# A change to a kernel

A Trainium2 kernel in raw Bass. Each change is traced through the code before it is run; then its result is given, and at the end why.

## The inputs

From the reference program:

~~~python
D_MODEL = 1024
BATCH = 1
SEQ = 128
DEPTH = 2
DEC_BATCH = 1
DEC_SEQ = 512
PAST_LEN = 128
GRID_W = 64
RMS_EPS = 1e-6
LN_EPS = 1e-5
N_MOD = 6
N_BRANCH = 3
RW_HEADS = 8
RW_HEAD_DIM = 64
RW_WIDTH = RW_HEADS * RW_HEAD_DIM
RW_LORA_W = 64
RW_LORA_A = 64
RW_LORA_G = 128
RW_GN_EPS = 64e-5
RW_SIZES = (RW_WIDTH, RW_WIDTH, RW_WIDTH, RW_LORA_W, RW_LORA_W, RW_LORA_A, RW_LORA_A, RW_LORA_G)
RW_COLS = sum(RW_SIZES)
CONV_WIDTH = 512
CONV_KERNEL = 31
ATT_HEADS = 8
ATT_KV_HEADS = 2
ATT_GROUP = ATT_HEADS // ATT_KV_HEADS
HEAD_DIM = 64
ROT_HALF = HEAD_DIM // 2
ROPE_THETA = 10000.0
Q_BLOCK = 128
PEER_HEADS = 8
PEER_N_KEYS = 128
PEER_N_EXPERTS = PEER_N_KEYS * PEER_N_KEYS
PEER_KEY_DIM = 128
PEER_HALF = PEER_KEY_DIM // 2
PEER_TOPK = 16
PEER_CHUNK = 128
IN_SIZES = (RW_COLS, 2 * CONV_WIDTH, ATT_HEADS * HEAD_DIM, ATT_KV_HEADS * HEAD_DIM, ATT_KV_HEADS * HEAD_DIM, N_BRANCH * D_MODEL)
IN_COLS = sum(IN_SIZES)
~~~

The reference program's inputs, by name, type and shape:

~~~text
x_prompt: float32 [1, 128, 1024]
x_sample: float32 [1, 512, 1024]
c: float32 [1, 1024]
cache_k: float32 [1, 2, 128, 2, 64]
cache_v: float32 [1, 2, 128, 2, 64]
state_wkv: float32 [1, 2, 2, 8, 64, 64]
c_ctx: float32 [1024]
w_mod: float32 [2, 1024, 6144]
b_mod: float32 [2, 6144]
w_in: float32 [2, 1024, 6784]
shift_mu_prev: float32 [2, 1920]
shift_mu_next: float32 [2, 1920]
rw_w0: float32 [2, 2, 512]
rw_w2: float32 [2, 2, 64, 512]
rw_a0: float32 [2, 2, 512]
rw_a2: float32 [2, 2, 64, 512]
rw_g2: float32 [2, 128, 512]
rw_k_k: float32 [2, 512]
rw_k_a: float32 [2, 512]
rw_r_k: float32 [2, 512]
rw_gn_w: float32 [2, 512]
rw_gn_b: float32 [2, 512]
w_out_rwkv: float32 [2, 512, 1024]
conv_w: float32 [2, 31, 512]
conv_b: float32 [2, 512]
conv_ln_w: float32 [2, 512]
conv_ln_b: float32 [2, 512]
w_out_conv: float32 [2, 512, 1024]
q_norm: float32 [2, 64]
k_norm: float32 [2, 64]
w_out_attn: float32 [2, 512, 1024]
w_o: float32 [2, 1024, 1024]
peer_wq: float32 [2, 1024, 1024]
peer_keys: float32 [2, 8, 2, 128, 64]
peer_u: float32 [2, 16384, 1024]
peer_v: float32 [2, 16384, 1024]
~~~

## The kernel

This version passes the check below. Parts that the changes do not touch are left out, as marked.

~~~python
from contextlib import ExitStack
import numpy as np
import concourse.bass as bass
from concourse import mybir
F32 = mybir.dt.float32
U32 = mybir.dt.uint32
ALU = mybir.AluOpType
ACT = mybir.ActivationFunctionType
AX = mybir.AxisListType.X
ds = bass.ds
P = 128
D = 1024
KD = D // P
DEPTH = 2
CTX, LAT = 128, 512
NTOK = CTX + LAT
TILES = NTOK // P
NMOD = 6
W = 512
HD = 64
HEADS = 8
PAIRS = HEADS // 2
RW_COLS = 1920
COL_LORA, COL_CONV, COL_Q, COL_KV, COL_GATE = 1536, 1920, 2944, 3456, 3712
IN_COLS = 6784
TAPS = 31
# ... lines 27 to 32 stand in the diff
RMS_EPS, LN_EPS, GN_EPS, KK_EPS = 1e-6, 1e-5, 64e-5, 1e-12
DECAY_SCALE = -float(np.exp(-0.5))
CORE_ROWS = P + 2
GROUPS = ((0, CTX), (CTX, LAT))
LORA_PAD = (1, CTX + 2)
LORA_W = NTOK + 3
CONV_PAD = (HALF_TAPS, CTX + 2 * HALF_TAPS)
CONV_W = NTOK + 3 * HALF_TAPS
CONV_SPAN = CONV_W - 2 * HALF_TAPS
# ... lines 42 to 44 left out
        self.dram = dram
class Steps:
    def __init__(self, engine, semaphore, base=0):
        self.engine, self.semaphore, self.base, self.n = engine, semaphore, base, 0
    def mark(self, instruction):
        self.n += 1
        instruction.then_inc(self.semaphore, 1)
    def step(self, instruction):
        self.mark(instruction)
        self.engine.wait_ge(self.semaphore, self.base + self.n)
    def wait_all(self):
        self.engine.wait_ge(self.semaphore, self.base + self.n)
# ... lines 57 to 59 left out
    def after(self, name, turn=0):
# ... lines 61 to 67 left out
def stage_semaphores(nc, stack):
# ... lines 69 to 71 left out
    banks = [[stack.enter_context(nc.semaphore(f"bank{b}_{k}"))
              for k in range(max(len(names) for (_, names), own in zip(STAGES, turn) if own == b))] for b in range(max(turn) + 1)]
    stages = {name: dict(zip(names, banks[own])) for (name, names), own in zip(STAGES, turn)}
    for name, names in OUTER_STAGES:
        stages[name] = {n: stack.enter_context(nc.semaphore(f"{name}_{n}")) for n in names}
    return stages
def clear(engine, before):
    engine.dma_reset()
    for semaphore in before.values():
        engine.sem_clear(semaphore)
# ... lines 82 to 107 left out
        last = nc.tensor.matmul(t.bank[4 + q % 2][rows, 0:MOD_HALF], t.ones[0:1, 0:2], bias[q % n][0:1, half * MOD_HALF:(half + 1) * MOD_HALF],
                                start=False, stop=True)
# ... lines 110 to 128 left out
        last = nc.scalar.copy(rows[q % 2][at, :], t.bank[4 + q % 2][at, 0:MOD_HALF])
# ... lines 130 to 145 left out
def begin_stage(nc, t, s, before, layer):
    chunks = (0, 2, 1, 3)
    with ExitStack() as mem:
        def sbuf(name, *shape):
            return mem.enter_context(nc.sbuf_tensor("begin_" + name, [P, *shape], F32))
        weights = [t.inputs_ahead[:, 0:KD * 512].rearrange("p (k n) -> p k n", k=KD), sbuf("weights", KD, 512), t.in_weights[1]]
# ... lines 152 to 157 left out
        turned = t.bank[0:4]
# ... lines 159 to 253 left out
def project_stage(nc, t, s, before, layer):
    BANKS = 6
    with ExitStack() as mem:
        def sbuf(name, *shape):
            return mem.enter_context(nc.sbuf_tensor("conv_" + name, [P, *shape], F32))
        weights = t.in_weights
# ... lines 260 to 264 left out
        conv_a, gate = t.y_rw, t.y_attn
# ... lines 266 to 437 left out
def qk_stage(nc, t, s, before, layer):
    with ExitStack() as mem:
        def sbuf(name, *shape):
            return mem.enter_context(nc.sbuf_tensor("qk_" + name, [P, *shape], F32))
# ... lines 442 to 445 left out
        keys = sbuf("keys", TILES + 1, 2, P)
# ... lines 447 to 472 left out
        def _(act):
# ... lines 474 to 476 left out
            for b in range(2):
                act.wait_ge(s["gate_product"], b + 1)
                nc.scalar.copy(gate_rows[:, b, CTX:NTOK], gate_banks[b][:, :]).then_inc(s["gate_emptied"], 1)
            for i in range(TILES + 1):
                act.wait_ge(s["turned"], i + 1)
                nc.scalar.copy(t.keys[:, :, i * P:(i + 1) * P],
                               t.bank[i % 2][:, 0:2 * P].rearrange("p (v n) -> p v n", v=2)).then_inc(s["copied"], 1)
                if i < TILES:
                    act.wait_ge(s["q_turned"], i + 1)
                    nc.scalar.copy(t.q_turned[:, :, i * P:(i + 1) * P], t.bank[2 + i % 2].rearrange("p (j n) -> p j n", j=PAIRS)).then_inc(s["q_copied"], 1)
                if i == 0:
                    act.wait_ge(s["gate_product"], 3)
                    nc.scalar.copy(gate_rows[:, 0:2, 0:CTX], gate_bank[:, 0:2 * P].rearrange("p (b n) -> p b n", b=2)).then_inc(s["gate_emptied"], 1)
            act.wait_ge(s["copied"], TILES + 1)
            act.wait_ge(s["q_copied"], TILES)
            act.wait_ge(s["gate_emptied"], 3)
        @block.tensor
        def _(pe):
            pe.wait_ge(s["gate_first"], 16)
            for b in range(2):
# ... lines 497 to 499 left out
                last.then_inc(s["gate_product"], 1)
# ... lines 501 to 504 left out
            last.then_inc(s["gate_product"], 1)
            for i in range(TILES + 1):
# ... lines 507 to 511 left out
                last.then_inc(s["turned"], 1)
                if i < TILES:
# ... lines 514 to 517 left out
                    last.then_inc(s["q_turned"], 1)
        @block.vector
        def _(dve):
# ... lines 521 to 534 left out
            for i in range(TILES + 1):
# ... lines 536 to 545 left out
                if i < TILES:
                    nc.vector.tensor_copy(keys[:, i, 0, :], t.qkv[:, i, 512:640]).then_inc(s["keys_ready"], 1)
# ... lines 548 to 550 left out
                for v in range(2):
                    nc.vector.tensor_copy(keys[:, i, 1, v * HD:(v + 1) * HD], own[:, (1 - v) * HD:(2 - v) * HD]).then_inc(s["keys_ready"], 1)
            dve.wait_ge(s["keys_ready"], 3 * TILES + 2)
QK = ("gate_first", "gate_loaded", "gate_product", "gate_emptied", "gate_stored", "q_turned", "q_copied", "loaded", "cache_loaded", "stored", "squared", "root", "turned", "copied", "keys_ready", "vector_steps")
def attention_stage(nc, t, s, before, layer):
    scale = HD ** -0.5
    NK = 5 * P
    ROUNDS = TILES * PAIRS
# ... lines 559 to 561 left out
    for r, (i, p) in enumerate(rounds):
        ahead = r + 1 < ROUNDS
# ... lines 564 to 571 left out
    with ExitStack() as mem:
        def sbuf(name, *shape):
            return mem.enter_context(nc.sbuf_tensor("attention_" + name, [P, *shape], F32))
# ... lines 575 to 580 left out
        gate_stored = (s["gate_stored0"], s["gate_stored1"])
# ... lines 582 to 587 left out
        def gate_part(i, h):
            first = 2 * (i + 1)
            if h < 6:
                b = first + h // 3
                return [(gate_bank[:, 0:LAT], b % GATE_PLACES, k, GROUPS[1]) for k in range(KD)[h % 3 * 3:h % 3 * 3 + 3]]
            return [(gate_bank[:, (h - 6) * P:(h - 5) * P], (first + h - 6) % GATE_PLACES, k, GROUPS[0]) for k in range(KD)]
        @block.sync
        def _(sp):
            sp.dma_start(mu_lora[:, :, :], t.dram["mu_lora"][layer, :, :, :]).then_inc(s["mu_loaded"], 16)
# ... lines 597 to 608 stand in the diff
        def _(pool):
            clear(pool, before)
        @block.tensor
        def _(pe):
            def scores(r):
# ... lines 614 to 616 left out
                for lo, hi in ((0, 512), (512, NK)) if i else ((0, P),):
                    for e in range(2):
                        rows, v = slice(e * HD, e * HD + HD), 0 if p // 2 == e else 1
                        at = P if i else 0
                        last = nc.tensor.matmul(scores_of[e][:, lo:hi], t.q_turned[rows, p, i * P:(i + 1) * P], t.keys[rows, v, at + lo:at + hi],
# ... lines 622 to 630 left out
            def gates(r, e):
                i, p = rounds[r]
                h = 2 * p + e
                if i == TILES - 1 and h == 0:
                    pe.wait_ge(s["gate_loaded"], 16)
                if h in (0, 3, 6):
                    pe.wait_ge(s["gate_emptied"], 3 * i + h // 3)
                for out, place, k, (lo, m) in gate_part(i, h):
                    last = nc.tensor.matmul(out, t.gate_weights[:, place, k, :], t.h[:, k, lo:lo + m], start=(k == 0), stop=(k == KD - 1))
                if h in GATE_HEADS:
                    last.then_inc(s["gate_product"], 1)
# ... lines 642 to 665 left out
        def _(dve):
# ... lines 667 to 686 left out
            def copy_turned(r, e):
                n = 4 * P if rounds[r][0] else P
                dve.wait_ge(s["tensor"], TENSOR.after(f"turned{r}_{e}"))
                nc.vector.tensor_copy(probs_turned[e][:, 0:n], turned_banks[e][:, 0:n]).then_inc(s["vector"], 1)
            def copy_y(i):
                dve.wait_ge(s["tensor"], TENSOR.after(f"mixed{(i + 1) * PAIRS - 1}"))
                nc.vector.tensor_copy(t.y_attn[:, :, i * P:(i + 1) * P], mixed_bank[:, :].rearrange("p (j n) -> p j n", j=PAIRS)).then_inc(s["vector"], 1)
            shifted = Steps(dve, s["lora_shifted"])
# ... lines 695 to 702 left out
            dve.wait_ge(s["mu_loaded"], 16)
# ... lines 704 to 718 left out
        def _(act):
            def empty_gates(i, n):
                act.wait_ge(s["gate_product"], 3 * i + n + 1)
                if n == 0 and i >= 2:
                    act.wait_ge(gate_stored[(i + 1) % 2], 16 * (i // 2))
                slot = (i + 1) % 2 * 2
                if n < 2:
                    nc.scalar.copy(gate_rows[:, slot + n, CTX:NTOK], gate_bank[:, 0:LAT]).then_inc(s["gate_emptied"], 1)
                else:
                    nc.scalar.copy(gate_rows[:, slot:slot + 2, 0:CTX], gate_bank[:, 0:2 * P].rearrange("p (b n) -> p b n", b=2)
                                   ).then_inc(s["gate_emptied"], 1)
# ... lines 730 to 737 left out
            for r, (i, p) in enumerate(rounds):
                for e in range(2):
                    if i:
                        act.wait_ge(s["tensor"], TENSOR.after(f"turned{r}_{e}"))
                        nc.scalar.copy(probs_turned[e][:, 4 * P:NK], turned_last[e]).then_inc(s["scalar"], 1)
                    if e == 1 and r + 1 < ROUNDS:
                        for ahead in range(2):
                            exponentials(r + 1, ahead)
# ... lines 746 to 752 stand in the diff
    VECTOR = Marks("own", "from_prev", "from_next", "shift_sum", "z", "kk", "rk", "rk_row", "kk_sum", "kk_eps", "a0", "a1", "w0", "w1",
                   "rk_sum", "bonus", "kk_inverse", "kk_done", *[f"{n}{d}" for d in range(2) for n in ("removal", "factor", "key")])
    SCALAR = Marks("kk_square", "kk_root", "a0", "a1", "gate", "decay_sigmoid0", "decay_sigmoid1", "decay0", "decay1")
    W0, A0, K_K, K_A, R_K = 0, 2, 4, 5, 6
    with ExitStack() as mem:
        def sbuf(name, *shape):
            return mem.enter_context(nc.sbuf_tensor("rw_in_" + name, [P, *shape], F32))
        rows, mu = sbuf("rows", 7, W), t.mu
        mu_own = sbuf("mu_own", 3 * W)
        w2, a2, g2 = sbuf("w2", W), sbuf("a2", W), sbuf("g2", W)
        lora = t.lora_mixed
        cur, prev, following = sbuf("cur", 3 * W), sbuf("prev", 3 * W), sbuf("next", 3 * W)
        z = sbuf("z", 4, W)
        extra = sbuf("extra", 2, W)
        per = [sbuf(f"direction{d}", 3, W) for d in range(2)]
# ... lines 768 to 776 stand in the diff
        stores = (s["z_stored"], s["extra_stored"], s["per0_stored"], s["per1_stored"])
        @block.sync
        def _(sp):
# ... lines 780 to 782 left out
            def store(i):
                at = ds(i * P, P)
                sp.wait_ge(s["vector"], VECTOR.after("kk_done", i))
                sp.sem_inc(s["loads_allowed"], 1)
                sp.dma_start(t.dram["rw_scratch"][at, 0:4, :], z[:, :, :]).then_inc(stores[0], 16)
                for d in range(2):
                    sp.wait_ge(s["vector"], VECTOR.after(f"key{d}", i))
                    sp.sem_inc(s["loads_allowed"], 1)
                    sp.wait_ge(s["scalar"], SCALAR.after(f"decay{d}", i))
                    sp.sem_inc(s["loads_allowed"], 1)
                    sp.dma_start(t.dram["rw_scratch"][at, 6 + 3 * d:9 + 3 * d, :], per[d][:, :, :]).then_inc(stores[2 + d], 16)
                sp.wait_ge(s["scalar"], SCALAR.after("gate", i))
                sp.sem_inc(s["loads_allowed"], 1)
# ... lines 796 to 800 left out
            with sp.Fori(1, TILES) as i:
                sp.wait_ge(s["vector"], VECTOR.after("z", i - 1))
                sp.sem_inc(s["loads_allowed"], 1)
                load(i)
# ... lines 805 to 833 stand in the diff
                    for k in range(KD):
                        last = nc.tensor.matmul(out[:, 0:m], gate_weights[b % 2][:, k, :], t.h[:, k, lo:lo + m], start=(k == 0), stop=(k == KD - 1))
                last.then_inc(s["gate_product"], 1)
            def products(i):
                pe.wait_ge(s["lora_taken"], i + 1)
                if i:
                    pe.wait_ge(s["vector"], VECTOR.after("w1", i - 1))
                    pe.wait_ge(s["scalar"], SCALAR.after("gate", i - 1))
# ... lines 842 to 848 left out
            gate(0)
            pe.wait_ge(s["products_loaded"], 48)
            products(0)
            gate(1)
            for i in range(1, TILES):
# ... lines 854 to 861 stand in the diff
            nc.scalar.activation(lora[:, 2, :], lora[:, 2, :], ACT.Sigmoid).then_inc(s["lora_ready"], 1)
            act.wait_ge(s["lora_ready"], 2)
            def empty(b):
                act.wait_ge(s["gate_product"], b + 1)
                if b >= 4:
                    act.wait_ge(gate_stored[b % 4], 16 * (b // 4))
                nc.scalar.copy(gate_rows[:, b % 4, CTX:NTOK], t.bank[5 + b % 2][:, 0:LAT])
                nc.scalar.copy(gate_rows[:, b % 4, 0:CTX], t.bank[7][:, 0:CTX]).then_inc(s["gate_emptied"], 1)
            nc.scalar.copy(lora_tile[:, :, :], lora[:, :, 0:P]).then_inc(s["lora_taken"], 1)
            for i in range(TILES):
                empty(2 * i)
# ... lines 873 to 876 left out
                if i + 1 < TILES:
                    act.wait_ge(s["products"], i + 1)
                    nc.scalar.copy(lora_tile[:, :, :], lora[:, :, (i + 1) * P:(i + 2) * P]).then_inc(s["lora_taken"], 1)
# ... lines 880 to 885 left out
                nc.scalar.copy(extra[:, 1, :], t.bank[4][:, :]).then_inc(s["scalar"], 1)
                empty(2 * i + 1)
                for d in range(2):
                    act.wait_ge(s["vector"], VECTOR.after(f"w{d}", i))
                    nc.scalar.activation(per[d][:, 0, :], per[d][:, 0, :], ACT.Sigmoid).then_inc(s["scalar"], 1)
# ... lines 891 to 898 stand in the diff
            own.step(nc.vector.tensor_tensor(mu_own[:, :], mu[:, 0, :], mu[:, 1, :], ALU.add))
            own.step(nc.vector.tensor_scalar(mu_own[:, :], mu_own[:, :], -1.0, 1.0, ALU.mult, ALU.add))
# ... lines 901 to 904 left out
            def tile(i, repeated):
# ... lines 906 to 909 left out
                done.mark(v.tensor_tensor(prev[:, :], prev[:, :], mu[:, 0, :], ALU.mult))
# ... lines 911 to 949 left out
def wkv_stage(nc, t, s, before, layer):
    QUADS = 2
# ... lines 952 to 957 left out
    with ExitStack() as mem:
        def sbuf(name, *shape):
            return mem.enter_context(nc.sbuf_tensor("wkv_" + name, [P, *shape], F32))
# ... lines 961 to 967 left out
        query, key = both("query", 2, W), [both(f"key{b}", 2, W) for b in range(2)]
        turned = [both(f"turned{q}", 2, 4, P) for q in range(QUADS)]
        scale = [both(f"scale{b}", PAIRS, 2) for b in range(2)]
        state, first_state, start = both("state", PAIRS, HD), both("first_state", PAIRS, HD), both("start", PAIRS, P)
# ... lines 972 to 977 left out
        def four_grams(flat):
            return flat.rearrange("p (h j n) -> p h j n", h=4, j=4)
# ... lines 980 to 985 stand in the diff
        def tile_of(i, d):
            return TILES - i if d and i else i
# ... lines 988 to 996 left out
        def _(sp):
# ... lines 998 to 1000 left out
                sp.dma_start(r_kk[d][:, 0, :], t.dram["rw_scratch"][rows, RW_R, :]).then_inc(signal("loaded", d), 16)
                sp.dma_start(r_kk[d][:, 1, :], t.dram["rw_scratch"][rows, RW_KK, :]).then_inc(signal("loaded", d), 16)
# ... lines 1003 to 1008 stand in the diff
                    sp.dma_start(halves[:, :], t.dram["halves"]).then_inc(s["sum_constants"], 16)
                load(0, d)
            for d in range(2):
                sp.dma_start(masks[d][:, 1:3, :], t.dram["square_constants"][3 + 3 * d:5 + 3 * d, :, :].rearrange("m p n -> p m n")).then_inc(s["constants"], 16)
                sp.dma_start(block_masks[d][:, :, :], t.dram["block_constants"][d, :, :, :]).then_inc(s["constants"], 16)
# ... lines 1014 to 1019 stand in the diff
                    if i + 1 < TILES:
                        sp.wait_ge(signal("factored", d), i + 1)
                        sp.wait_ge(signal("tile_summed", d), i + 1)
                        load(i + 1, d)
                for q in range(QUADS):
                    n = i * QUADS + q
                    for d in range(2):
                        sp.wait_ge(signal("out_copied", d), n + 1)
                        rows = slice(tile_of(i, d) * P, tile_of(i, d) * P + P)
                        sp.dma_start(t.dram["out_scratch"][d, rows, q * 4 * HD:(q + 1) * 4 * HD], out[q][d][:, :]).then_inc(signal(f"out{q}_stored", d), 16)
                        if q == 1 and i + 2 < TILES:
                            load_value(i + 2, d)
                        if n == 1:
                            sp.wait_ge(signal("state_done", d), 2)
                            sp.dma_start(t.dram["state_out"][layer, d, :, :, :].rearrange("j p e -> p j e"), first_state[d][:, :, :]).then_inc(s["state_stored"], 16)
            for d in range(2):
                for q in range(QUADS):
                    sp.wait_ge(signal(f"out{q}_stored", d), 16 * TILES)
# ... lines 1038 to 1047 stand in the diff
                wait("loaded", d, 48 * (i + 1))
                if i:
                    wait("masked", d, 8 * i)
                mm(pass_bank(d, 0), masks[d][:, 0, :], own[d][:, 0, :], start=True, stop=True).then_inc(signal("summed", d), 1)
            def sum_tile(i, d):
                if i:
                    wait("inv_ready", d, 2 * i)
                for p in range(PAIRS):
                    last = mm(pass_bank(d, 1)[:, 2 * p:2 * p + 2], own[d][:, 0, p * P:(p + 1) * P], halves[:, d:d + 2], start=True, stop=True)
                last.then_inc(signal("tile_summed", d), 1)
            def turn(n, half, d):
# ... lines 1059 to 1072 left out
                last.then_inc(signal("turned", d), 1)
# ... lines 1074 to 1087 left out
            def side_of(n, d):
# ... lines 1089 to 1092 left out
                last.then_inc(signal("side", d), 1)
# ... lines 1094 to 1153 left out
            def between(n, place):
# ... lines 1155 to 1174 left out
                if n % 2 == 0 and n + 2 < STEPS:
                    for d in range(2):
                        if place == 8:
# ... lines 1178 to 1188 stand in the diff
            for k in range(4):
                grams_of(0, k)
            for d in range(2):
                side_of(0, d)
            for n in range(STEPS):
                for b in range(1, LEVELS + 1):
                    for d in range(2):
# ... lines 1196 to 1203 left out
                        last.then_inc(signal("inner", d), 1)
# ... lines 1205 to 1220 left out
        def _(act):
# ... lines 1222 to 1233 left out
            def copy_turned(n, half, d):
                wait("turned", d, 2 * n + half + 1)
                nc.scalar.copy(turned[n % 2][d][:, half, :, :], pass_bank(d, 1 - half).rearrange("p (j n) -> p j n", j=4)).then_inc(signal("turn_copied", d), 1)
            def copy_right_side(n, d):
                wait("rhs", d, n + 1)
                nc.scalar.copy(rhs[d][:, :, :], heads(pass_bank(d, 0)[:, 0:4 * HD])).then_inc(signal("rhs_copied", d), 1)
            def copy_first(n, d):
                wait("u_first", d, n + 1)
                nc.scalar.copy(u[d][FIRST[d], :, :], heads(pass_bank(d, 0)[FIRST[d], 0:4 * HD])).then_inc(signal("u_first_copied", d), 1)
            def copy_second(n, d):
                wait("u", d, n + 1)
                nc.scalar.copy(u[d][SECOND[d], :, :], heads(pass_bank(d, 0)[SECOND[d], 0:4 * HD])).then_inc(signal("u_copied", d), 1)
            def copy_out(n, d):
                wait("out", d, n + 1)
# ... lines 1248 to 1260 stand in the diff
                        for d in range(2):
                            finish(n - 1, d)
# ... lines 1263 to 1276 left out
        @block.vector
        def _(dve):
# ... lines 1279 to 1287 stand in the diff
            def factors(i, d, which=range(4)):
                keys = key[i % 2][d]
                for part in which:
                    if part == 0:
                        wait("exps_done", d, i + 1)
                        v.tensor_tensor(keys[:, 1, :], keys[:, 0, :], own[d][:, 2, :], ALU.mult)
# ... lines 1294 to 1297 left out
                    else:
                        v.tensor_tensor(keys[:, 0, :], keys[:, 0, :], own[d][:, 1, :], ALU.mult).then_inc(signal("factored", d), 1)
# ... lines 1300 to 1311 left out
            def begin_inverse(n):
                for d in range(2):
                    wait("side", d, n + 1)
# ... lines 1315 to 1326 left out
            def begin_state(n, d):
                i, pairs = n // 2, slice(n % 2 * 2, n % 2 * 2 + 2)
                if i == 0:
                    dve.sem_inc(signal("started", d), 1)
                    return
                if i == 1:
                    dve.wait_ge(s["state_loaded"], 32)
# ... lines 1334 to 1381 left out
            for d in range(2):
                less_own(0, d)
# ... lines 1384 to 1389 stand in the diff
            begin_turned_inverse(0)
            begin_inverse(0)
            for n in range(STEPS):
                for b in range(1, LEVELS + 1):
                    for d in range(2):
                        wait("inner", d, LEVELS * n + b)
                        v.tensor_tensor(inner[d][:, :, :], blocks(banks(d)[0][:, 0:4 * HB]), block_masks[1 - d][:, b, :].unsqueeze(1).to_broadcast([P, 4, HB]),
# ... lines 1397 to 1409 left out
                sum_right_side(STEPS - 1, d)
            for d in range(2):
# ... lines 1412 to 1418 stand in the diff
           "paired", "inv_ready", "started", "inner_masked", "added", "state_added", "state_done")])
def rwkv_output_stage(nc, t, s, before, layer):
# ... lines 1421 to 1423 left out
    with ExitStack() as mem:
        def sbuf(name, *shape):
            return mem.enter_context(nc.sbuf_tensor("rw_out_" + name, [P, *shape], F32))
        def both(name, *shape):
            return [sbuf(f"{name}{b}", *shape) for b in range(2)]
        rows = sbuf("rows", 2, W)
        outs, extra, y = both("outs", 2, W), both("extra", 2, W), both("y", W)
# ... lines 1431 to 1443 left out
        def _(sp):
            def load_branch(n):
# ... lines 1446 to 1450 left out
                sp.dma_start(gates[n % 2][:, :, :], t.dram["gate_scratch"][3 * n + 1:3 * n + 3, :, :].rearrange("r p n -> p r n")).then_inc(gates_loaded[n % 2], 16)
# ... lines 1452 to 1468 left out
        def _(pe):
# ... lines 1470 to 1484 left out
            def turn(i):
# ... lines 1486 to 1490 left out
                last.then_inc(s["turned"], 1)
# ... lines 1492 to 1516 left out
        def _(dve):
# ... lines 1518 to 1522 left out
            def turn(i):
                dve.wait_ge(s["turned"], i + 1)
                v.tensor_copy(t.y_rw[:, :, i * P:(i + 1) * P], turn_bank.rearrange("p (j n) -> p j n", j=4)).then_inc(s["y_copied"], 1)
            def gate(n):
                dve.wait_ge(s["sigmoid"], n + 1)
                for r, (g, source) in enumerate((g, source) for g, source in ((1, branch_banks), (0, (context_bank[:, 0:P], context_bank[:, P:2 * P])))):
                    lo, m = GROUPS[g]
                    out = t.h[:, n, lo:lo + m]
                    dve.wait_ge(s["branch"], 3 * n + (1 if g else 3))
                    v.tensor_tensor(out, gates[n % 2][:, 0, lo:lo + m], source[0][:, 0:m], ALU.mult).then_inc(s["gated"], 1)
                    if g:
                        dve.wait_ge(s["branch"], 3 * n + 2)
                    dve.wait_ge(s["gated"], 6 * n + 3 * r + 1)
                    v.tensor_tensor(product[:, 0:m], gates[n % 2][:, 1, lo:lo + m], source[1][:, 0:m], ALU.mult).then_inc(s["gated"], 1)
                    dve.wait_ge(s["gated"], 6 * n + 3 * r + 2)
                    v.tensor_tensor(out, out, product[:, 0:m], ALU.add).then_inc(s["gated"], 1)
                dve.wait_ge(s["gated"], 6 * n + 6)
# ... lines 1540 to 1611 left out
def context_stage(nc, t, s, before, layer):
# ... lines 1613 to 1615 left out
    with ExitStack() as mem:
        def sbuf(name, *shape):
            return mem.enter_context(nc.sbuf_tensor("merge_" + name, [P, *shape], F32))
# ... lines 1619 to 1623 left out
        keys = t.key_rows.rearrange("p (h n) -> p h n", h=HEADS)
# ... lines 1625 to 1649 left out
        def _(pe):
# ... lines 1651 to 1659 left out
            def project():
# ... lines 1661 to 1734 left out
        def _(dve):
            v = nc.vector
            done = Steps(dve, s["vector"])
            def gate(n):
                (i, g), (lo, m) = units[n], GROUPS[units[n][1]]
                if g == 0 and i in (0, FIRST):
                    dve.wait_ge(s["sigmoid"], i // FIRST + 1)
                dve.wait_ge(s["product"], n + 1)
                v.tensor_tensor(product[:, 0:m], gates[:, i, lo:lo + m], t.bank[n % BANKS][:, 0:m], ALU.mult).then_inc(s["gated"], 1)
                dve.wait_ge(s["gated"], n + 1)
                v.tensor_tensor(t.h[:, i, lo:lo + m], t.h[:, i, lo:lo + m], product[:, 0:m], ALU.add).then_inc(s["added"], 1)
                dve.wait_ge(s["added"], n + 1)
# ... lines 1747 to 1797 left out
def peer_stage(nc, t, s, before, layer):
# ... lines 1799 to 1803 left out
    with ExitStack() as mem:
        def sbuf(name, *shape, dtype=F32):
            return mem.enter_context(nc.sbuf_tensor("peer_" + name, [P, *shape], dtype))
# ... lines 1807 to 1810 left out
        query, keys = sbuf("query", P), t.key_rows.rearrange("p (h n) -> p h n", h=HEADS)
# ... lines 1812 to 1902 left out
        def _(act):
# ... lines 1904 to 1927 left out
            for i in range(TILES):
# ... lines 1929 to 1951 left out
                if i < TILES - 1:
# ... lines 1953 to 1955 left out
                    nc.scalar.copy(out[:, :].rearrange("p (c n) -> p c n", c=2), t.psum[:, 2 * (i % 2):2 * (i % 2) + 2, :]).then_inc(s["emptied"], 1)
        @block.vector
        def _(dve):
# ... lines 1959 to 1972 left out
            dve.sem_inc(s["looked_up"], 1)
# ... lines 1974 to 1985 left out
            def gate(i):
                return t.gate_rows[:, 1, min(i, 1), :]
# ... lines 1988 to 2004 left out
            for i in range(TILES):
                if i:
                    dve.wait_ge(s["row_copied"], 2 * i)
                for j in range(HEADS):
# ... lines 2009 to 2012 left out
                    weights = Steps(dve, s["weight_steps"], n * 2)
# ... lines 2014 to 2045 left out
SCRATCH = {"rkv_scratch": (TILES * CORE_ROWS, 3 * W), "rw_scratch": (NTOK, RW_BLOCKS, W), "out_scratch": (2, NTOK, W),
           "gate_scratch": (GATE_BLOCKS, P, NTOK)}
OUTER_STAGES = (("start", ("loaded", "zeroed")), ("finish", ("stored",)))
STAGES = (("begin", BEGIN), ("project", PROJECT), ("qk", QK),
          ("attention", ATTENTION), ("rwkv_inputs", RWKV_INPUTS), ("wkv", WKV), ("rwkv_output", RWKV_OUTPUT),
          ("context", CONTEXT), ("peer", PEER))
def layer_stages(nc, t, stages, layer):
    with ExitStack() as after:
        layer_body(nc, t, stages, layer, after)
def layer_body(nc, t, stages, layer, after):
    with ExitStack() as held:
# ... lines 2057 to 2082 stand in the diff
        t.out_weights, t.query_weights = kept("last_weights", KD, D), kept("query_weights", KD, D)
        t.key_rows = t.gate_rows[:, 0, 0, :]
# ... lines 2085 to 2087 left out
        context_stage(nc, t, stages["context"], stages["rwkv_output"], layer)
    peer_stage(nc, t, stages["peer"], stages["context"], layer)
def build(nc, d):
    with ExitStack() as stack:
        t = Tensors(d)
        def sbuf(name, shape, dtype=F32):
            return stack.enter_context(nc.sbuf_tensor(name, shape, dtype))
        stages = stage_semaphores(nc, stack)
        t.psum = stack.enter_context(nc.psum_tensor("psum", [P, 8, 512], F32))
        t.bank = [t.psum[:, b, :] for b in range(8)]
# ... lines 2098 to 2107 left out
        with nc.Block() as block:
# ... lines 2109 to 2116 left out
            def _(dve):
                nc.vector.memset(t.table_start[:, :], 0.0).then_inc(s["zeroed"], 1)
                dve.wait_ge(s["zeroed"], 1)
# ... lines 2120 to 2127 left out
def square_constants():
# ... lines 2129 to 2131 left out
    for direction in range(2):
        before = (row < col) if direction == 0 else (row > col)
# ... lines 2134 to 2209 left out
~~~

## The check

Each version is built for the chip and then run in the instruction-level simulator with its race detector on. The run must end, and the outputs must be finite and agree with the reference within bounds. A version can fail by a data race, a semaphore race, a deadlock, NaN or inf, wrong values, a read of memory that it has not written, or a refusal by the build. The simulator fills memory that was never written with NaN and refuses most reads of bytes that still belong to an earlier tile.

## Change 1, to the kernel above

~~~diff
--- before.py
+++ after.py
@@ -27,6 +27,7 @@
 HALF_TAPS = TAPS // 2
 GATE_BLOCKS = 3 * KD
 GATES_BESIDE_ATTENTION = 12
+GATES_BEFORE_RECURRENCE = 2
 GATE_PLACES = 10
 QUERIES_AHEAD = 3
 EXPERTS, KEYS, TOPK = 16384, 128, 16
@@ -597,12 +598,15 @@
             sp.dma_start(t.mu[:, :, :], t.dram["mu_rows"][layer, :, :].partition_broadcast(P)).then_inc(s["mu_rows_loaded"], 16)
             sp.dma_start(t.gate_weights[:, 0:2, :, :].rearrange("p b k n -> p b (k n)"),
                          t.dram["w_gate"][layer, GATE_PLACES:GATE_PLACES + 2, :, :, :].rearrange("b p k n -> p b (k n)")).then_inc(s["gate_loaded"], 16)
+            for b in range(2):
+                sp.dma_start(t.next_gate_weights[b][:, :, :], t.dram["w_gate"][layer, GATES_BESIDE_ATTENTION + b, :, :, :]).then_inc(s["next_gates_loaded"], 16)
             for i in range(TILES):
                 sp.wait_ge(s["gate_emptied"], 3 * (i + 1))
                 pair, slot = i + 1, (i + 1) % 2
                 sp.dma_start(t.dram["gate_scratch"][2 * pair:2 * pair + 2, :, :].rearrange("b p n -> p b n"), gate_rows[:, slot * 2:slot * 2 + 2, :]
                              ).then_inc(gate_stored[slot], 16)
             sp.wait_ge(s["mu_rows_loaded"], 16)
+            sp.wait_ge(s["next_gates_loaded"], 32)
             sp.wait_ge(gate_stored[0], 32)
             sp.wait_ge(gate_stored[1], 48)
         @block.gpsimd
@@ -746,7 +750,7 @@
                     if 2 * p + e in GATE_HEADS:
                         empty_gates(i, GATE_HEADS.index(2 * p + e))
             act.wait_ge(s["gate_emptied"], 3 * TILES)
-ATTENTION = ("mu_loaded", "mu_rows_loaded", "lora_shifted", "tensor", "vector", "scalar", "gate_loaded", "gate_product", "gate_emptied", "gate_stored0", "gate_stored1")
+ATTENTION = ("next_gates_loaded", "mu_loaded", "mu_rows_loaded", "lora_shifted", "tensor", "vector", "scalar", "gate_loaded", "gate_product", "gate_emptied", "gate_stored0", "gate_stored1")
 RW_R, RW_K, RW_V, RW_KK, RW_BONUS, RW_GATE, RW_DIRECTION = 0, 1, 2, 3, 4, 5, 6
 RW_BLOCKS = 12
 def rwkv_inputs_stage(nc, t, s, before, layer):
@@ -768,9 +772,9 @@
         square, rk, a = sbuf("square", W), sbuf("rk", W), sbuf("a", 2, W)
         total, root, inverse, dot = (sbuf(n, HEADS) for n in ("total", "root", "inverse", "dot"))
         lora_tile = sbuf("lora_tile", 3, P)
-        gate_weights = [sbuf(f"gate_weights{b}", KD, P) for b in range(2)]
+        gate_weights = t.next_gate_weights
         gate_rows = t.y_rw
-        GATES_HERE = GATE_BLOCKS - GATES_BESIDE_ATTENTION
+        GATES_HERE = GATE_BLOCKS - GATES_BESIDE_ATTENTION - GATES_BEFORE_RECURRENCE
         block = mem.enter_context(nc.Block())
         gate_loaded = (s["gate_loaded0"], s["gate_loaded1"])
         gate_stored = (s["gate_stored0"], s["gate_stored1"], s["gate_stored2"], s["gate_stored3"])
@@ -805,29 +809,26 @@
                 store(i - 1)
             store(TILES - 1)
             for semaphore in stores:
-                sp.wait_ge(semaphore, 16 * TILES)
+                sp.wait_ge(semaphore, 16 * (TILES - 1))
         @block.gpsimd
         def _(pool):
             clear(pool, before)
             def gate_load(b):
-                if b >= 2:
-                    pool.wait_ge(s["gate_product"], b - 1)
+                pool.wait_ge(s["gate_product"], b - 1)
                 nc.gpsimd.dma_start(gate_weights[b % 2][:, :, :], t.dram["w_gate"][layer, GATES_BESIDE_ATTENTION + b, :, :, :]).then_inc(gate_loaded[b % 2], 16)
             def gate_store(b):
                 pool.wait_ge(s["gate_emptied"], b + 1)
                 nc.gpsimd.dma_start(t.dram["gate_scratch"][GATES_BESIDE_ATTENTION + b, :, :], gate_rows[:, b % 4, :]).then_inc(gate_stored[b % 4], 16)
-            gate_load(0)
-            gate_load(1)
             for b in range(2, GATES_HERE + 2):
-                if b < GATES_HERE:
+                if b <= GATES_HERE:
                     gate_load(b)
                 gate_store(b - 2)
-            for b in range(4):
-                pool.wait_ge(gate_stored[b], 16 * GATES_HERE // 4)
+            pool.wait_ge(gate_loaded[GATES_HERE % 2], 16 * (GATES_HERE // 2))
         @block.tensor
         def _(pe):
             def gate(b):
-                pe.wait_ge(gate_loaded[b % 2], 16 * (b // 2 + 1))
+                if b >= 2:
+                    pe.wait_ge(gate_loaded[b % 2], 16 * (b // 2))
                 for out, (lo, m), used in ((t.bank[5 + b % 2], GROUPS[1], b - 1), (t.bank[7], GROUPS[0], b)):
                     if used > 0:
                         pe.wait_ge(s["gate_emptied"], used)
@@ -854,8 +855,8 @@
                 products(i)
                 gate(2 * i)
                 gate(2 * i + 1)
-            gate(GATES_HERE - 2)
-            gate(GATES_HERE - 1)
+            for b in range(2 * TILES, GATES_HERE):
+                gate(b)
         @block.scalar
         def _(act):
             nc.scalar.activation(lora[:, 0, :], lora[:, 0, :], ACT.Tanh).then_inc(s["lora_ready"], 1)
@@ -891,8 +892,8 @@
                 for d in range(2):
                     act.wait_ge(s["scalar"], SCALAR.after(f"decay_sigmoid{d}", i))
                     nc.scalar.mul(per[d][:, 0, :], per[d][:, 0, :], DECAY_SCALE).then_inc(s["scalar"], 1)
-            empty(GATES_HERE - 2)
-            empty(GATES_HERE - 1)
+            for b in range(2 * TILES, GATES_HERE):
+                empty(b)
         @block.vector
         def _(dve):
             own = Steps(dve, s["mu_summed"])
@@ -980,6 +981,8 @@
         gram = [[four_grams(unread[:, 0:size]), four_grams(unread[:, size:2 * size])],
                 [four_grams(unwritten[:, 0:size]), sbuf("gram", 4, 4, P)]]
         inner = both("inner", 4, HB)
+        late_gates = [turned[1][b][:, :, :, :].rearrange("p a j n -> p (a j n)")[:, 0:NTOK] for b in range(GATES_BEFORE_RECURRENCE)]
+        FIRST_LATE_GATE = GATE_BLOCKS - GATES_BEFORE_RECURRENCE
         block = mem.enter_context(nc.Block())
         def signal(name, d):
             return s[f"{name}{d}"]
@@ -1003,6 +1006,7 @@
             def load_value(i, d):
                 rows = slice(tile_of(i, d) * P, tile_of(i, d) * P + P)
                 sp.dma_start(value[i % 2][d][:, :], t.dram["rw_scratch"][rows, RW_V, :]).then_inc(signal(f"value{i % 2}_loaded", d), 16)
+            sp.dma_start(t.next_gate_weights[1][:, :, :], t.dram["w_gate"][layer, FIRST_LATE_GATE + 1, :, :, :]).then_inc(s["late_gate_loaded"], 16)
             for d in range(2):
                 sp.dma_start(masks[d][:, 0, :], t.dram["square_constants"][2 + 3 * d, :, :]).then_inc(s["sum_constants"], 16)
                 if d == 0:
@@ -1014,6 +1018,8 @@
             for d in range(2):
                 load_value(0, d)
                 sp.dma_start(state[d][:, :, :], t.dram["state_in"][layer, d, :, :, :].rearrange("j p e -> p j e")).then_inc(s["state_loaded"], 16)
+            sp.wait_ge(s["inputs_stored"], 1)
+            for d in range(2):
                 load_value(1, d)
             for i in range(TILES):
                 for d in range(2):
@@ -1038,10 +1044,27 @@
             sp.wait_ge(s["state_stored"], 32)
         @block.gpsimd
         def _(pool):
+            for name in ("z_stored", "extra_stored", "per0_stored", "per1_stored"):
+                pool.wait_ge(before[name], 16 * TILES)
+            for b in range(4):
+                pool.wait_ge(before[f"gate_stored{b}"], 16 * len(range(b, FIRST_LATE_GATE - GATES_BESIDE_ATTENTION, 4)))
             clear(pool, before)
+            pool.sem_inc(s["inputs_stored"], 1)
+            for b in range(GATES_BEFORE_RECURRENCE):
+                pool.wait_ge(s["late_gate_copied"], b + 1)
+                nc.gpsimd.dma_start(t.dram["gate_scratch"][FIRST_LATE_GATE + b, :, :], late_gates[b]).then_inc(s[f"late_gate{b}_stored"], 16)
+            for b in range(GATES_BEFORE_RECURRENCE):
+                pool.wait_ge(s[f"late_gate{b}_stored"], 16)
         @block.tensor
         def _(pe):
             mm = nc.tensor.matmul
+            def late_gate(b):
+                if b:
+                    pe.wait_ge(s["late_gate_loaded"], 16)
+                for out, (lo, m) in ((t.bank[4 + b], GROUPS[1]), (t.bank[b], GROUPS[0])):
+                    for k in range(KD):
+                        last = mm(out[:, 0:m], t.next_gate_weights[b][:, k, :], t.h[:, k, lo:lo + m], start=(k == 0), stop=(k == KD - 1))
+                last.then_inc(s["late_gate"], 1)
             def wait(name, d, n):
                 pe.wait_ge(signal(name, d), n)
             def sum_rows(i, d):
@@ -1178,11 +1201,13 @@
                             sum_rows(n // 2 + 1, d)
                         if place == 9:
                             sum_tile(n // 2 + 1, d)
+            late_gate(0)
             pe.wait_ge(s["sum_constants"], 48)
             for d in range(2):
                 sum_rows(0, d)
             for d in range(2):
                 sum_tile(0, d)
+            late_gate(1)
             for half in range(2):
                 for d in range(2):
                     turn(0, half, d)
@@ -1248,13 +1273,22 @@
                 if n >= 2:
                     wait(f"out{n % 2}_stored", d, 16 * (n // 2))
                 nc.scalar.copy(out[n % 2][d][:, :], pass_bank(d, 1)[:, 0:4 * HD]).then_inc(signal("out_copied", d), 1)
+            def copy_late_gate(b):
+                act.wait_ge(s["late_gate"], b + 1)
+                nc.scalar.copy(late_gates[b][:, CTX:NTOK], t.bank[4 + b][:, 0:LAT])
+                nc.scalar.copy(late_gates[b][:, 0:CTX], t.bank[b][:, 0:CTX]).then_inc(s["late_gate_copied"], 1)
+            copy_late_gate(0)
             for d in range(2):
                 exponentials(0, d)
             for d in range(2):
                 tile_scale(0, d)
+            act.wait_ge(s["inputs_stored"], 1)
+            copy_late_gate(1)
             for half in range(2):
                 for d in range(2):
                     copy_turned(0, half, d)
+            for b in range(GATES_BEFORE_RECURRENCE):
+                act.wait_ge(s[f"late_gate{b}_stored"], 16)
             for n in range(STEPS):
                 if n:
                     for finish in (copy_first, copy_second, copy_out):
@@ -1279,9 +1313,6 @@
             v = nc.vector
             def wait(name, d, n):
                 dve.wait_ge(signal(name, d), n)
-            for d in range(2):
-                v.memset(start[d][:, :, :], 0.0).then_inc(s["zeroed"], 1)
-            dve.wait_ge(s["zeroed"], 2)
             def less_own(i, d):
                 wait("sum_read", d, i + 1)
                 v.tensor_tensor(query[d][:, 0, :], pass_bank(d, 0), own[d][:, 0, :], ALU.subtract).then_inc(signal("before_done", d), 1)
@@ -1384,6 +1415,11 @@
             for d in range(2):
                 factors(0, d)
             dve.wait_ge(s["constants"], 64)
+            dve.wait_ge(s["inputs_stored"], 1)
+            for d in range(2):
+                v.memset(start[d][:, :, :], 0.0).then_inc(s["zeroed"], 1)
+            dve.wait_ge(s["zeroed"], 2)
+            dve.wait_ge(s["late_gate_copied"], GATES_BEFORE_RECURRENCE)
             for k in range(4):
                 for d in range(2):
                     mask_gram(0, k, d)
@@ -1412,7 +1448,7 @@
                 end_state(STEPS - 1, d)
             for d in range(2):
                 wait("state_done", d, STEPS)
-WKV = ("constants", "sum_constants", "state_loaded", "state_stored", "zeroed",
+WKV = ("inputs_stored", "late_gate_loaded", "late_gate", "late_gate_copied", "late_gate0_stored", "late_gate1_stored", "constants", "sum_constants", "state_loaded", "state_stored", "zeroed",
        *[f"{n}{d}" for d in range(2) for n in (
            "loaded", "value0_loaded", "value1_loaded", "out0_stored", "out1_stored", "summed", "tile_summed", "turned", "gram", "side", "rhs", "inner",
            "outer", "u_first", "crossed", "u", "out", "sum_read", "exps_done", "scale_done", "turn_copied", "rhs_copied", "u_first_copied", "rhs_summed", "u_copied", "out_copied", "before_done", "factored", "masked",
@@ -2057,26 +2093,28 @@
         def sbuf(stack, name, *shape):
             return stack.enter_context(nc.sbuf_tensor(name, [P, *shape], F32))
         t.y_rw, t.y_conv, t.y_attn = (sbuf(held, n, 4, NTOK) for n in ("y_rw", "y_conv", "y_attn"))
-        with ExitStack() as inner:
-            t.lora = sbuf(inner, "lora", 3, LORA_W)
-            t.inputs_ahead = sbuf(inner, "inputs_ahead", 3 * NTOK + 2 * 3 * W)
-            t.lora_mixed = t.inputs_ahead[:, 0:3 * NTOK].rearrange("p (j n) -> p j n", j=3)
-            t.mu = t.inputs_ahead[:, 3 * NTOK:].rearrange("p (k n) -> p k n", k=2)
-            with ExitStack() as inmost:
-                t.qkv = sbuf(inmost, "qkv", TILES, 768)
-                with ExitStack() as weights:
-                    t.conv_in = sbuf(weights, "conv_in", 4, CONV_W)
-                    t.in_weights = [sbuf(weights, f"in_weights{b}", KD, 512) for b in range(2)]
-                    begin_stage(nc, t, stages["begin"], stages["peer"], layer)
-                    project_stage(nc, t, stages["project"], stages["begin"], layer)
-                t.keys = sbuf(inmost, "keys", 2, 6 * P)
-                t.q_turned = sbuf(inmost, "q_turned", PAIRS, NTOK)
-                t.gate_weights = sbuf(inmost, "gate_weights", GATE_PLACES, KD, P)
-                t.cached_v = sbuf(inmost, "cached_v", P)
-                qk_stage(nc, t, stages["qk"], stages["project"], layer)
-                attention_stage(nc, t, stages["attention"], stages["qk"], layer)
-            rwkv_inputs_stage(nc, t, stages["rwkv_inputs"], stages["attention"], layer)
-        wkv_stage(nc, t, stages["wkv"], stages["rwkv_inputs"], layer)
+        with ExitStack() as ahead:
+            with ExitStack() as inner:
+                t.lora = sbuf(inner, "lora", 3, LORA_W)
+                t.inputs_ahead = sbuf(inner, "inputs_ahead", 3 * NTOK + 2 * 3 * W)
+                t.lora_mixed = t.inputs_ahead[:, 0:3 * NTOK].rearrange("p (j n) -> p j n", j=3)
+                t.mu = t.inputs_ahead[:, 3 * NTOK:].rearrange("p (k n) -> p k n", k=2)
+                with ExitStack() as inmost:
+                    t.qkv = sbuf(inmost, "qkv", TILES, 768)
+                    with ExitStack() as weights:
+                        t.conv_in = sbuf(weights, "conv_in", 4, CONV_W)
+                        t.in_weights = [sbuf(weights, f"in_weights{b}", KD, 512) for b in range(2)]
+                        begin_stage(nc, t, stages["begin"], stages["peer"], layer)
+                        project_stage(nc, t, stages["project"], stages["begin"], layer)
+                    t.next_gate_weights = [ahead.enter_context(nc.sbuf_tensor(f"next_gate_weights{b}", [P, KD, P], F32, side="right")) for b in range(2)]
+                    t.keys = sbuf(inmost, "keys", 2, 6 * P)
+                    t.q_turned = sbuf(inmost, "q_turned", PAIRS, NTOK)
+                    t.gate_weights = sbuf(inmost, "gate_weights", GATE_PLACES, KD, P)
+                    t.cached_v = sbuf(inmost, "cached_v", P)
+                    qk_stage(nc, t, stages["qk"], stages["project"], layer)
+                    attention_stage(nc, t, stages["attention"], stages["qk"], layer)
+                rwkv_inputs_stage(nc, t, stages["rwkv_inputs"], stages["attention"], layer)
+            wkv_stage(nc, t, stages["wkv"], stages["rwkv_inputs"], layer)
         rwkv_output_stage(nc, t, stages["rwkv_output"], stages["wkv"], layer)
         def kept(name, *shape, dtype=F32):
             return after.enter_context(nc.sbuf_tensor(name, [P, *shape], dtype, side="right"))
~~~

### Trace

1. The diff, hunk by hunk.
 - Constants: GATES_BEFORE_RECURRENCE = 2.
 - Attention: two DMAs fill `t.next_gate_weights[0..1]` with w_gate blocks 12 and 13; new semaphore `next_gates_loaded`.
 - rwkv_inputs: `gate_weights` becomes `t.next_gate_weights` and GATES_HERE = 24-12-2 = 10. SP waits 16*(TILES-1) on the z, extra and per stores. Pool's load loop, PE's waits and the tail loops change, and the gate-store waits leave.
 - wkv: `late_gates` are views of `turned[1]`. There is a new load of block 23, an `inputs_stored` signal, PE `late_gate`, ACT `copy_late_gate`, a moved memset of `start`, and new semaphore names.
 - layer_body: a stack `ahead` with two right-side buffers of 4 KiB per partition each.

2. Attention. Both DMAs add to one semaphore, and `sp.wait_ge(s["next_gates_loaded"], 32)` needs both in full. The buffers are allocated after `project_stage` closes, so `in_weights` and `conv_in` are gone. `gate(0)` and `gate(1)` in the next stage read them without a wait, after the SP wait and the block's end.

3. Pool loads in rwkv_inputs. The loop runs b = 2..11.
 - b=2: the load waits gate_product >= 1, so `gate(0)` has read place 0.
 - b=6: it waits for 5, which is `gate(4)`.
 - b=10: it waits for 9, which is `gate(8)`, and loads block 22 into place 0.
 - b=11: there is only a store, of gate 9.
 `gate_loaded[0]` gets loads 2, 4, 6, 8, 10 = 80, and the final wait is 16*5 = 80. `gate_loaded[1]` gets 3, 5, 7, 9 = 64; PE's last wait there is 16*(9//2) = 64. For `gate(8)` PE waits 64, and load 10 cannot add before `gate(8)` ends. The counts agree.

4. Tails. PE issues gates 0, 1, then 2i and 2i+1 up to 9; `range(10, 10)` is empty. ACT empties 0..9 alike. Stores by slot: 0, 4, 8; 1, 5, 9; 2, 6; 3, 7. Pool's waits in wkv compute len(range(b, 10, 4)) = 3, 3, 2, 2, which match. They stand before `clear`, so no pending increment meets a cleared semaphore.

5. Deadlock question in wkv. Pool waits only for DMAs already issued, then increments `inputs_stored`. ACT copies gate 0, runs the exponentials, waits for `inputs_stored`, copies gate 1, copies turned(0), then waits for the late stores. Pool stores after `late_gate_copied`. DVE's `less_own` and `factors` stand before its new waits, so the exponentials are fed. No circle appears.

6. Late gates. `late_gate(0)` reads block 22, complete by Pool's wait of 80. `late_gate(1)` waits 16 on the load of block 23, whose buffer was last read by `gate(9)`, before the barrier. The outputs are banks 4, 0 and 5, 1; the larger is 512 fp32, one bank as the Trainium skill allows. The definitions of `pass_bank` and `banks` are left out, so their distinctness is not shown. The late views have 1024 floats cut to 640. ACT waits for both late stores before its step loop refills `turned[1]`. Blocks 22 and 23 reach `gate_scratch` before the stage ends.

7. Moved DRAM reads. `load(0, d)` and `load_value(0, d)` read tile 0 for both directions, since `tile_of(0, d)` is 0. `tile_of(1, 1)` is 4, the tile whose stores are not awaited; `load_value(1, d)` comes after SP's `inputs_stored` wait. Later loads follow it too. This closes for DRAM.

8. The source bytes in SBUF. SP now leaves rwkv_inputs while tile 4's stores may still read z, extra and per, and the wkv stage reuses that space. Which wkv buffers lie there? Taking plain left-to-right allocation, in floats from the end of the y tensors:
 - rwkv_inputs: lora 1929, inputs_ahead 4992, rows 3584, mu_own 1536, w2/a2/g2 1536, cur/prev/next 4608. So z starts at 18185 and ends at 20233, extra ends at 21257, per ends at 24329.
 - wkv: three row DMAs per tile (`loaded` at 48) fill own (3,W both = 3072) and r_kk (2,W both = 2048); value takes 2048 and masks 768, so 7936 before block_masks and halves. Then query 2048, key 4096, turned 4096 and scale 32 put `state` at 18208 or later, ending at 18720 or later.
 Their declarations are partly left out (lines 961 to 967 and 972 to 977). Anything declared after `start` instead lies higher, and value[0] is also loaded before the guard.

9. Test the writers there.
 - `start` is zeroed after DVE's `inputs_stored` wait: guarded.
 - `late_gates[1]` is written after ACT's wait: guarded.
 - `state[d]` is written by `sp.dma_start(state[d][:, :, :], ...)`, which stands before `sp.wait_ge(s["inputs_stored"], 1)`.
 - `scale[0]` is written by `tile_scale(0, d)`, also before ACT's wait.
 By this sum both fall in z. The store of tile 4 from z has been awaited by nobody then: SP's wait was 64, and z_stored reaches 80 only for Pool. The state load is issued on the same SP queue after the store, but the Trainium skill says issue order on one engine or queue is not completion order for DMAs, so that alone does not show the store complete. Does `loaded` order `scale`? It signals the later loads; whether these cover the earlier store is left open.

10. t.h and y_rw. `gram` sits on `unread` and `unwritten`, whose definitions are left out. 4096 floats fit t.h, and y_rw held the gate rows. `mask_gram` follows both `inputs_stored` and `late_gate_copied` >= 2, so either reading closes.

11. Space. The right-side buffers add 8 KiB to qk, attention and wkv; rwkv_inputs is level. The totals cannot be formed. PE, ACT and DMA operands are ordinary fp32 and legal.

12. Weighing. Counts, deadlock order, DRAM order and data all close. The fault found is step 9: SBUF bytes of z rewritten while tile 4's store has no awaited completion. It rests on a layout whose declarations are partly hidden, and on the detector not treating one queue as FIFO. The forecast is a data race, with a pass not far behind.

Verdict before the run: it fails with a data race (chance of passing: 46 in 100).

### Result

The version passed the check. It also gave the right result on a Trainium2 chip.

## Why change 1 passed

A near version read memory that it had not written, or went out of bounds:

~~~text
RuntimeError: Attempt to read data for sbuf tensor rw_in_extra (id: 77) accessed memory that's potentially conflicting with
  - wkv_start0 (line 961, 
~~~

From that version to this one:

~~~diff
--- before.py
+++ after.py
@@ -1048,5 +1048,5 @@
                 pool.wait_ge(before[name], 16 * TILES)
             for b in range(4):
-                pool.wait_ge(before[f"gate_stored{b}"], 16 * (FIRST_LATE_GATE - GATES_BESIDE_ATTENTION) // 4)
+                pool.wait_ge(before[f"gate_stored{b}"], 16 * len(range(b, FIRST_LATE_GATE - GATES_BESIDE_ATTENTION, 4)))
             clear(pool, before)
             pool.sem_inc(s["inputs_stored"], 1)
@@ -1283,4 +1283,5 @@
             for d in range(2):
                 tile_scale(0, d)
+            act.wait_ge(s["inputs_stored"], 1)
             copy_late_gate(1)
             for half in range(2):
@@ -1313,7 +1314,4 @@
             def wait(name, d, n):
                 dve.wait_ge(signal(name, d), n)
-            for d in range(2):
-                v.memset(start[d][:, :, :], 0.0).then_inc(s["zeroed"], 1)
-            dve.wait_ge(s["zeroed"], 2)
             def less_own(i, d):
                 wait("sum_read", d, i + 1)
@@ -1419,4 +1417,7 @@
             dve.wait_ge(s["constants"], 64)
             dve.wait_ge(s["inputs_stored"], 1)
+            for d in range(2):
+                v.memset(start[d][:, :, :], 0.0).then_inc(s["zeroed"], 1)
+            dve.wait_ge(s["zeroed"], 2)
             dve.wait_ge(s["late_gate_copied"], GATES_BEFORE_RECURRENCE)
             for k in range(4):
~~~

It passes because the rewritten stage keeps its first writes to `start` behind completion of the previous stage's last stores. SP now leaves rwkv_inputs at `sp.wait_ge(semaphore, 16 * (TILES - 1))`, so tile 4's stores may still read `z`, `extra` and `per`, while wkv reuses that space. Pool waits for `16 * TILES` on all four store semaphores and only then runs `pool.sem_inc(s["inputs_stored"], 1)`. DVE's memset of `start` follows `dve.wait_ge(s["inputs_stored"], 1)`.

The message names `rw_in_extra` and `wkv_start0`. In the near version the memset opened DVE's program, with no wait on `inputs_stored`. The line that stores `extra` is left out of the print, but SP leaves `extra_stored` one store short, so the reader still pending is tile 4's store. In the old kernel SP's wait for `16 * TILES` protected the same memset.

The rule comes from a skill page: DMA data is known to have landed only at the full semaphore count. The message shows the checker enforcing the reuse.

The other two differing hunks were not shown separately by a run. The near count, `16 * 10 // 4` = 40, could never be met in slots 2 and 3, which end at 32. The ACT wait guards `late_gates[1]`, which step 8's layout, once `start0` lies over `extra`, places at least partly in `z`.

The trace in hindsight. Step 9 went wrong. It rightly closed the place that mattered, "guarded" for `start`, and then forecast a race of `state` and `scale` against tile 4's store from `z`. The message puts `start0` over `extra`, so under step 8's layout `state` and `scale` do lie in `z`; the checker still accepted them.

What was assumed is that an unawaited store is not ordered before these writes. The printed order in `store(i)` sends `z` after `kk_done`, before both `per` stores and before the wait on `gate`; the `state` load comes still later on the same SP queue. What satisfied the checker is not shown. Within one ring a later packet's write comes after an earlier packet's read, but nothing is ordered across engines, over which a DMA's packets may be spread.

Step 9 also skipped `copy_late_gate(0)`, which writes `turned[1][0]` before ACT's wait and may reach `z` too. The passing version leaves all three writes (`state`, `scale` and `late_gates[0]`) before the wait; the one chip result was right.

To carry over. When SP stops awaiting a stage's last DMA stores before its SBUF is reused, list every early writer of the next stage and find the completion wait before each (on the store, or on later DMAs of the same queue that use all of the store's engines), or, for a DMA write, whether it follows the store's read in the same ring.
